# A change to a kernel

A Trainium2 kernel in Tile for eight cores. Each change is traced through the code before it is run; then its result is given, and at the end why.

## The inputs

From the reference program:

~~~python
D_MODEL = 1024
BATCH = 1
SEQ = 512
DEPTH = 2
GRID_W = 64
CTX_LEN = 256
D_FF = ((8 * D_MODEL // 3 + 255) // 256) * 256
HALF_STEP = 0.5
N_MOD = 9
RMS_EPS = 1e-6
NEG_INF = -1e30
CONV_CH = D_MODEL // 4
CONV_K = 3
POOL_CH = D_MODEL // 4
POOL_WINDOWS = (2, 4, 8, 16)
POOL_GROUP = POOL_CH // 4
NA_HEAD_DIM = 64
NA_CH = D_MODEL // 2
NA_HEADS = NA_CH // NA_HEAD_DIM
NA_KH_MAX = 8
NA_KW = 16
NA_QC = 16
NA_KB = NA_QC + NA_KW - 1
D_MIX = CONV_CH + POOL_CH + NA_CH
OFF_B = CONV_CH
OFF_C = 2 * CONV_CH
OFF_P = 3 * CONV_CH
OFF_Q = 3 * CONV_CH + POOL_CH
OFF_K = OFF_Q + NA_CH
OFF_V = OFF_K + NA_CH
D_IN = OFF_V + NA_CH
kernel_name = 'hybrid_conv_pool_neighbourhood_macaron_dit'
_drawn_inputs = setup_float32
def setup_float32(seed: int = 0) -> dict:
    key = jax.random.key(0)
    ks = jax.random.split(key, 16)
    f32 = jnp.float32
    nrm = lambda k, shape, s: jax.random.normal(k, shape, f32) * s
    return {
        'x': nrm(ks[0], (BATCH, SEQ, D_MODEL), 1.0),
        'c': nrm(ks[1], (BATCH, D_MODEL), 1.0),
        'ctx': nrm(ks[2], (BATCH, CTX_LEN, D_MODEL), 1.0),
        'c_ctx': nrm(ks[3], (D_MODEL,), 1.0),
        'w_mod': nrm(ks[4], (DEPTH, D_MODEL, N_MOD * D_MODEL), 0.5 * D_MODEL ** -0.5),
        'b_mod': nrm(ks[5], (DEPTH, N_MOD * D_MODEL), 0.01),
        'norm_g': 1.0 + nrm(ks[6], (DEPTH, 3, D_MODEL), 0.02),
        'ffn_w_in': nrm(ks[7], (DEPTH, 2, D_MODEL, 2 * D_FF), D_MODEL ** -0.5),
        'ffn_w_out': nrm(ks[8], (DEPTH, 2, D_FF, D_MODEL), D_FF ** -0.5),
        'w_in': nrm(ks[9], (DEPTH, D_MODEL, D_IN), D_MODEL ** -0.5),
        'conv_w': nrm(ks[10], (DEPTH, CONV_K, CONV_CH), CONV_K ** -0.5),
        'pool_w': nrm(ks[11], (DEPTH, len(POOL_WINDOWS), POOL_GROUP, POOL_GROUP), POOL_GROUP ** -0.5),
        'pool_scale': 1.0 + nrm(ks[12], (DEPTH, POOL_CH), 0.1),
        'rpb': nrm(ks[13], (DEPTH, NA_HEADS, 2 * NA_KH_MAX - 1, 2 * NA_KW - 1), 0.1),
        'w_out': nrm(ks[14], (DEPTH, D_MIX, D_MODEL), D_MIX ** -0.5),
        'final_g': 1.0 + nrm(ks[15], (D_MODEL,), 0.02),
    }
def setup_float32(seed=0):
    import zlib
    import numpy as np
    out = dict(_drawn_inputs(seed))
    spreads = {}
    factors = {'b_mod': 3.664, 'norm_g': 4.777, 'pool_scale': 10.053, 'rpb': 55.624, 'final_g': 8.216}
    for name, (base, spread) in spreads.items():
        noise = np.random.default_rng([zlib.crc32(name.encode()), seed]).standard_normal(out[name].shape)
        drawn = base * np.exp(spread * noise) if base else spread * noise
        out[name] = __import__('jax').numpy.asarray(drawn.astype(out[name].dtype))
    for name, factor in factors.items():
        out[name] = (out[name] * factor).astype(out[name].dtype)
    return out
def setup_inputs():
    return {k: jnp.asarray(v).astype(jnp.bfloat16) for k, v in setup_float32(0).items()}
~~~

## The kernel

This version passes the check below. Parts that the changes do not touch are left out, as marked.

~~~python
import ml_dtypes
import numpy as np
import concourse.bass as bass
from concourse import mybir
BF = mybir.dt.bfloat16
F32 = mybir.dt.float32
I32 = mybir.dt.int32
ACT = mybir.ActivationFunctionType
ALU = mybir.AluOpType
AXL = mybir.AxisListType
R8 = ("core_a", "core_b", "hbm")
D = 1024
FF = 352
KT = ((0, 128), (128, 128), (256, 96))
EPS = 1e-6
NEG = -1e30
MAGIC = 0x5F3759DF
BLOCKS = ((0, 1), (0, 1, 2), (1, 2, 3), (2, 3))
OFF_Q, OFF_K, OFF_V = 1024, 1536, 2048
GROUPS = [list(range(8))]
def input_shard_spec():
    return {
        "x": (None, R8, None),
        "ctx": (None, R8, None),
        "ffn_w_out": (None, None, R8, None),
        "conv_w": (None, None, R8),
        "rpb": (None, R8, None, None),
        "pool_w": (None, ("core_a", "core_b"), "hbm", None),
        "pool_scale": (None, ("core_a", "core_b")),
    }
def pool_matrix(n, w):
    t = np.arange(n)
    left = w // 2
    lo = np.clip(t - left, 0, n)
    hi = np.clip(t + w - left, 0, n)
    tp = t[:, None]
    m = ((tp >= lo) & (tp < hi)) / (hi - lo)[None, :]
    return m - np.eye(n)
# ... lines 39 to 66 left out
    eps = np.full((128, 32), EPS * D / 64 - hi)
# ... lines 68 to 70 left out
class Kernel:
    def __init__(self, tc, ins, outs):
        self.tc, self.nc, self.ins, self.out = tc, tc.nc, ins, outs[0]
        self.sem_next = 0
    def send(self, dst, src, **pattern):
        cc = self.cc
        sem = cc.sems[self.sem_next]
        self.sem_next += 1
        inc = cc.remote_dma_broadcast_einops(dst[:], src[:], remote_sem=sem, **pattern)
        cc.wait_inc(sem, inc, acquire=[dst[:]])
    def no_dep(self, later, earlier):
        for a in later:
            for b in earlier:
                self.tc.declare_no_dep(a.ins, b.ins, reason="disjoint parts of one tile")
    def gather(self, dst, src):
        self.send(dst, src, repeat="R p f -> S p R f")
    def alltoall(self, dst, src):
        self.send(dst, src, rearrange="R p S f -> S p R f")
    def load(self, out, in_, eng=None, after=None):
        d = (eng or self.nc.sync).dma_start(out=out, in_=in_)
        if after is not None:
            self.tc.add_manual_dep(
                d.ins, after.ins.name,
                mybir.DependencyInfo(mybir.DependencyClass.Sync, mybir.DependencyReason.DATA),
                reason="paced load")
        return d
    def plan(self, key, cost, out, in_):
        self.queue.append((key, cost, out, in_))
    def pop(self, budget):
        self.credit = min(self.credit + budget, 2.4) if budget else 0.0
        while self.queue and self.credit >= self.queue[0][1] - 0.3:
            self.credit -= self.pop1()
    def pop1(self):
        key, cost, out, in_ = self.queue.pop(0)
        self.load(out, in_, after=self.mark)
        return cost
    def need(self, key):
        while any(q[0] == key for q in self.queue):
            self.pop1()
    def modulation(self, wm, ntile, bias, land, name):
        nc = self.nc
        ps = self.pss.tile([128, 16, 2], F32, name="ps_mod", tag="S")
        for t in range(ntile):
            for j in range(8):
                nc.tensor.matmul(
                    ps[:, t, :], lhsT=wm[:, j, t * 128 : (t + 1) * 128], rhs=self.sc[:, j],
                    start=(j == 0), stop=(j == 7),
                )
        mine = self.res.tile([128, ntile * 2], F32, name=f"mod_{name}")
        self.mark = nc.vector.tensor_tensor(
            mine[:].rearrange("p (t v) -> p t v", v=2), ps[:, :ntile, :],
            bias[:].unsqueeze(2).to_broadcast([128, ntile, 2]), ALU.add,
        )
        self.gather(land, mine)
    v3 = staticmethod(lambda ap: ap.rearrange("p (m t) -> p m t", t=32))
    @staticmethod
    def per_m(ap):
        return ap.unsqueeze(2).to_broadcast([128, 8, 32])
    def square(self, s):
        sq = self.tmp.tile([128, 256], BF, name="sq")
        self.nc.scalar.activation(sq[:], self.x[s][:], ACT.Square)
        self.sq[s] = sq
    def mean_square(self, ss, s):
        nc, sq = self.nc, self.sq[s]
        nc.tensor.matmul(ss, lhsT=self.ones, rhs=self.eps, start=True, stop=False)
        for m in range(8):
            nc.tensor.matmul(ss, lhsT=self.ones, rhs=sq[:, m * 32 : (m + 1) * 32], start=False, stop=(m == 7))
    def rsqrt(self, ss, n, mid=None):
        nc = self.nc
        y = self.tmp.tile([128, 96], F32, name="rs0")
        nc.vector.tensor_scalar(y[:, :n].bitcast(I32), ss.bitcast(I32), -0.5, float(MAGIC), ALU.mult, ALU.add)
        if mid:
            mid()
        for it in range(2):
            a = self.tmp.tile([128, 96], F32, name="rsa")
            nc.vector.scalar_tensor_tensor(a[:, :n], y[:, :n], -0.5, y[:, :n], ALU.mult, ALU.mult)
            b = self.tmp.tile([128, 96], F32, name="rsb")
            nc.vector.tensor_tensor(b[:, :n], a[:, :n], ss, ALU.mult)
            y2 = self.tmp.tile([128, 96], F32, name=f"rs{it + 1}")
            nc.vector.scalar_tensor_tensor(y2[:, :n], b[:, :n], 1.5, y[:, :n], ALU.add, ALU.mult)
            y = y2
        return y
    def rstd(self, s, mid=None):
        ss = self.pss.tile([128, 32], F32, name="ps_ss", tag="S")
        self.mean_square(ss[:], s)
        return self.rsqrt(ss[:], 32, mid)[:, :32].unsqueeze(1).to_broadcast([128, 8, 32])
    def b1(self, s, part=3):
        nc, land, x = self.nc, self.yland[s], self.x[s]
        if part & 1:
            t1 = self.tmp.tile([128, 4, 256], BF, name="t1")
            nc.vector.tensor_tensor(t1[:], land[:, 0:4, :], land[:, 4:8, :], ALU.add)
            t2 = self.t2 = self.tmp.tile([128, 2, 256], BF, name="t2")
            nc.vector.tensor_tensor(t2[:], t1[:, 0:2, :], t1[:, 2:4, :], ALU.add)
        if part & 2:
            t2 = self.t2
            t3 = self.tmp.tile([128, 256], F32, name="t3", bufs=1)
            nc.vector.tensor_tensor(t3[:], t2[:, 0, :], t2[:, 1, :], ALU.add)
            nc.vector.tensor_tensor(x[:], x[:], t3[:], ALU.add)
    def b1_pe(self, s):
        nc, land, x = self.nc, self.yland[s], self.x[s]
        ps = self.psy.tile([128, 256], F32, name="ps_sum", tag="Y")
        for r in range(8):
            nc.tensor.matmul(ps[:], lhsT=self.ident, rhs=land[:, r, :], start=(r == 0), stop=(r == 7))
        nc.vector.tensor_tensor(x[:], x[:], ps[:], ALU.add)
        self.square(s)
    def b2(self, s, l, n, eng=None, mid=None):
        nc, x, v3 = self.nc, self.x[s], self.v3
        xs = self.tmp.tile([128, 256], F32, name="xs")
        (eng or nc.gpsimd).tensor_tensor(v3(xs[:]), v3(x[:]), self.per_m(self.G[l, n, s]), ALU.mult)
        rb = self.rstd(s, mid)
        hs = self.tmp.tile([128, 256], F32, name="hs")
        nc.vector.tensor_tensor(v3(hs[:]), v3(xs[:]), rb, ALU.mult)
        h = self.tmp.tile([128, 256], BF, name=f"h{s}")
        nc.vector.tensor_tensor(v3(h[:]), v3(hs[:]), self.per_m(self.shift[l, n, s]), ALU.add)
        self.gather(self.hland[s], h)
    def b2_ss(self, s):
        ss = self.pss.tile([128, 32], F32, name="ps_ss", tag="S")
        self.mean_square(ss[:], s)
        ms = self.ms[s] = self.tmp.tile([128, 32], F32, name="ms")
        self.nc.vector.tensor_copy(ms[:], ss[:])
    def pool_norm(self, s, g):
        x, v3, pool = self.x[s], self.v3, self.nc.gpsimd
        ms = self.ms[s]
        new = lambda name: self.tmp.tile([128, 32], F32, name=name, bufs=1)
        xs = self.tmp.tile([128, 256], F32, name="xs")
        pool.tensor_tensor(v3(xs[:]), v3(x[:]), self.per_m(g), ALU.mult)
        y = new("pr0")
        pool.tensor_scalar(y[:].bitcast(I32), ms[:].bitcast(I32), -0.5, float(MAGIC), ALU.mult, ALU.add)
        for it in range(2):
            a, b, c, y2 = new("pra"), new("prb"), new("prc"), new(f"pr{it + 1}")
            pool.tensor_tensor(a[:], y[:], y[:], ALU.mult)
            pool.tensor_tensor(b[:], a[:], ms[:], ALU.mult)
            pool.tensor_scalar(c[:], b[:], -0.5, 1.5, ALU.mult, ALU.add)
            pool.tensor_tensor(y2[:], c[:], y[:], ALU.mult)
            y = y2
        return xs, y[:].unsqueeze(1).to_broadcast([128, 8, 32])
    def b2_pool(self, s, l, n, pre=None):
        v3, pool = self.v3, self.nc.gpsimd
        xs, rb = pre or self.pool_norm(s, self.G[l, n, s])
        hs = self.tmp.tile([128, 256], F32, name="hs")
        pool.tensor_tensor(v3(hs[:]), v3(xs[:]), rb, ALU.mult)
        h = self.tmp.tile([128, 256], BF, name=f"h{s}")
        pool.tensor_tensor(v3(h[:]), v3(hs[:]), self.per_m(self.shift[l, n, s]), ALU.add)
        self.gather(self.hland[s], h)
    def y_store(self, y, ps, mp, i, gate, eng):
        eng = bool(eng)
        dst = y[:].rearrange("p S (m t) -> p m S t", t=32)[:, 2 * mp + i]
        src = ps[:, i, :].rearrange("p (S t) -> p S t", t=32)
        sc = gate[:, 2 * mp + i : 2 * mp + i + 1]
        if eng:
            self.mark = self.nc.vector.tensor_scalar(dst, src, sc, None, ALU.mult)
        else:
            self.mark = self.nc.scalar.activation(dst, src, ACT.Copy, scale=sc)
        for other, mp2, e in self.stored:
            if mp2 != mp and e != eng:
                self.no_dep([self.mark], [other])
        self.stored.append((self.mark, mp, eng))
        return self.mark
    def ffn(self, s, l, n, vec=(), loads=(1.1, 1.1, 1.1, 1.1)):
        nc = self.nc
        w1, w2 = self.w1[l, n], self.w2[l, n]
        gate = self.gate[l, 2 * n, s]
        land = self.hland[s][:].rearrange("p R (m t) -> p R m t", t=32)
        g = self.gpool.tile([128, 3, 256], BF, name="g")
        for kt, (o, sz) in enumerate(KT):
            ps = self.psa.tile([128, 2, 256], F32, name="ps_ab", tag="A")
            for half in range(2):
                for m in range(8):
                    c0 = half * FF + o
                    nc.tensor.matmul(ps[:sz, half, :], lhsT=w1[:, m, c0 : c0 + sz], rhs=land[:, :, m, :], start=(m == 0), stop=(m == 7))
            th = self.tmp.tile([128, 256], F32, name="th")
            self.mark = nc.scalar.activation(th[:sz, :], ps[:sz, 0, :], ACT.Tanh, scale=0.5)
            u = self.tmp.tile([128, 256], F32, name="u")
            nc.vector.scalar_tensor_tensor(u[:sz, :], th[:sz, :], 1.0, ps[:sz, 0, :], ALU.add, ALU.mult)
            nc.vector.tensor_tensor(g[:sz, kt, :], u[:sz, :], ps[:sz, 1, :], ALU.mult)
            self.pop(loads[kt])
            yield
        def mm(ps, i, m, kt):
            sz = KT[kt][1]
            return nc.tensor.matmul(ps[:, i, :], lhsT=w2[:sz, kt, m * 128 : (m + 1) * 128], rhs=g[:sz, kt, :],
                             start=(i == 0 and kt == 0), stop=(i == 1 and kt == 2))
        y = self.ypool.tile([128, 8, 256], BF, name=f"y{s}", tag="y", bufs=2)
        late = self.pss.tile([128, 4, 256], F32, name="ps_y2", tag="S")
        pss = [self.psy.tile([128, 2, 256], F32, name="ps_y", tag="Y")[:] for _ in range(2)] + [late[:, 0:2], late[:, 2:4]]
        for mp in range(3):
            for i in range(2):
                for kt in range(2):
                    mm(pss[mp], i, 2 * mp + i, kt)
        yield
        for mp in range(4):
            mms = [mm(pss[mp], i, 2 * mp + i, kt) for i in range(2) for kt in ((2,) if mp < 3 else range(3))]
            if mp == 3:
                self.no_dep(mms, stores)
            stores = [self.y_store(y, pss[mp], mp, i, gate, 2 * mp + i in vec) for i in range(2)]
            if mp == 1:
                yield
        self.stored.clear()
        self.alltoall(self.yland[s], y)
        self.pop(loads[3])
        yield
    def token_major(self, s, engs):
        land = self.hland[s][:].rearrange("p R (m t) -> p R m t", t=32)
        hb = self.gpool.tile([128, 8, 2, 128], BF, name="hb", bufs=2)
        for b in range(2):
            src = land[:, 4 * b : 4 * b + 4] if s == 2 else land[:, :, :, 16 * b : 16 * b + 16]
            engs[b].tensor_copy(hb[:, :, b, :].rearrange("p m (r c) -> p r m c", c=32 if s == 2 else 16), src)
        return hb
    def p_hb(self, s, engs):
        self.hb[s] = self.token_major(s, engs)
    def p_qk(self, s, l, kv_only=False):
        nc = self.nc
        w = self.win[l]
        land = self.hland[s][:].rearrange("p R (m t) -> p R m t", t=32)
        ps = self.psa.tile([128, 2, 256], F32, name="ps_in", tag="A")
        for m in range(8):
            nc.tensor.matmul(ps[:, 0, :], lhsT=w[:, m, 0:128], rhs=land[:, :, m, :], start=(m == 0), stop=(m == 7))
        kcopy = lambda: nc.vector.tensor_copy(self.k[s][0:64, :], ps[64:128, 0, :])
        if s != 0:
            kcopy()
        if not kv_only:
            if s == 2:
                nc.scalar.activation(self.q[s][0:64, :], ps[0:64, 0, :], ACT.Copy, scale=0.125)
            else:
                nc.scalar.activation(
                    self.q[s][0:64, :].rearrange("p (b r c) -> p r b c", b=2, c=16),
                    ps[0:64, 0, :].rearrange("p (r b c) -> p r b c", b=2, c=16), ACT.Copy, scale=0.125)
        return kcopy
    def p_gates(self, s, l):
        nc = self.nc
        w = self.win[l]
        land = self.hland[s][:].rearrange("p R (m t) -> p R m t", t=32)
        ps = self.psa.tile([128, 2, 256], F32, name="ps_in", tag="A")
        for m in range(8):
            nc.tensor.matmul(ps[:96, 1, :], lhsT=w[:, m, 128:224], rhs=land[:, :, m, :], start=(m == 0), stop=(m == 7))
        cs = self.tmp.tile([32, 256], F32, name="cs")
        nc.scalar.activation(cs[:], ps[64:96, 1, :], ACT.Copy)
        if s == 2:
            bt, ut = self.bC[:], self.uC[:, 1:257]
        else:
            bt = self.bX[:].rearrange("p (r c) -> p r c", c=64)[:, :, 32 * s : 32 * s + 32]
            ut = self.uX[:, 1:513].rearrange("p (r c) -> p r c", c=64)[:, :, 32 * s : 32 * s + 32]
        v = (lambda ap: ap) if s == 2 else (lambda ap: ap.rearrange("p (r c) -> p r c", c=32))
        nc.scalar.activation(bt, v(ps[32:64, 1, :]), ACT.Copy)
        ucopy = lambda: nc.vector.tensor_tensor(ut, v(ps[0:32, 1, :]), v(cs[:]), ALU.mult)
        if s != 0:
            ucopy()
        return ucopy
    def p_vals(self, s, l):
        nc, hb, w = self.nc, self.hb.pop(s), self.win[l]
        pv = self.psy.tile([128, 2, 96], F32, name="ps_vp", tag="Y")
        for b in range(2):
            for m in range(8):
                nc.tensor.matmul(pv[:, b, :], lhsT=hb[:, m, b, :], rhs=w[:, m, 224:320], start=(m == 0), stop=(m == 7))
        self.mark = nc.scalar.activation(self.vp[s][:], pv[:], ACT.Copy)
        self.pop(1.5)
    def conv(self, l, u, b, n, dst):
        nc = self.nc
        ps = self.psy.tile([128, 512], F32, name="ps_cv", tag="Y")
        for t in range(3):
            nc.tensor.matmul(ps[:32, :n], lhsT=self.cdiag[l][:, t * 32 : (t + 1) * 32], rhs=u[:, t : t + n], start=(t == 0), stop=(t == 2))
        for o, v in dst:
            nc.vector.tensor_tensor(o, v(ps[:32, :n]), v(b[:]), ALU.mult)
    def conv_x(self, l):
        nat = lambda s: (lambda ap: ap.rearrange("p (r c) -> p r c", c=64)[:, :, 32 * s : 32 * s + 32])
        self.conv(l, self.uX, self.bX, 512, [
            (self.mix[s][96:128, :].rearrange("p (r c) -> p r c", c=32), nat(s)) for s in range(2)])
    def soft_a(self, S, L):
        nc = self.nc
        mx = self.tmp.tile([128, 1], F32, name="mx")
        nc.vector.tensor_reduce(mx[:], S[:, :L], AXL.X, ALU.max, negate=True)
        p = self.tmp.tile([128, 640], BF, name="p")
        sm = self.tmp.tile([128, 1], F32, name="sm")
        nc.scalar.activation(p[:, :L], S[:, :L], ACT.Exp, bias=mx[:], accum_out=sm[:])
        return p, sm, L
    def soft_b(self, st):
        nc = self.nc
        p, sm, L = st
        ri = self.tmp.tile([128, 1], F32, name="ri")
        nc.vector.reciprocal(ri[:], sm[:])
        pn = self.tmp.tile([128, 640], BF, name="pn")
        nc.vector.tensor_scalar(pn[:, :L], p[:, :L], ri[:], None, ALU.mult)
        return pn
    def transpose_p(self, pn, nt, whole=False):
        nc = self.nc
        tp = self.psa.tile([128, 5, 128], BF, name="ps_t", tag="A")
        for i in range(nt):
            nc.tensor.transpose(tp[:, i, :], pn[:, i * 128 : (i + 1) * 128], self.ident)
        pt = self.tmp.tile([128, 5, 128], BF, name="pt")
        h = nt if whole else nt // 2
        nc.scalar.activation(pt[:, :h, :], tp[:, :h, :], ACT.Copy)
        if h < nt:
            nc.vector.tensor_copy(pt[:, h:nt, :], tp[:, h:nt, :])
        return pt
    def values(self, out_ps, pt, values):
        for i, v in enumerate(values):
            self.nc.tensor.matmul(out_ps, lhsT=v, rhs=pt[:, i, :], start=(i == 0), stop=(i == len(values) - 1))
    def c_scores(self):
        S = self.pss.tile([128, 2, 512], F32, name="ps_S", tag="S")
        for b in range(2):
            self.nc.tensor.matmul(S[:, b, 0:256], lhsT=self.q[2][:, b * 128 : (b + 1) * 128], rhs=self.k[2][:], start=True, stop=True)
        return [(S[:, b, :], 256) for b in range(2)]
    def c_transposes(self, st):
        nc = self.nc
        tp = self.psa.tile([128, 4, 128], BF, name="ps_t", tag="A")
        for b in range(2):
            for i in range(2):
                nc.tensor.transpose(tp[:, 2 * b + i, :], st[b][:, i * 128 : (i + 1) * 128], self.ident)
        pt = self.tmp.tile([128, 5, 128], BF, name="pt")
        nc.scalar.activation(pt[:, :4, :], tp[:], ACT.Copy)
        return [pt[:, 0:2, :], pt[:, 2:4, :]]
    def c_mix(self, pts):
        nc, mix = self.nc, self.mix[2]
        pp = self.psy.tile([128, 256], F32, name="ps_pool", tag="Y")
        for b in range(2):
            nc.tensor.matmul(pp[:96, :], lhsT=self.vp[2][:, b, :], rhs=self.ptab[:, 2048 + b * 256 : 2048 + (b + 1) * 256], start=(b == 0), stop=(b == 1))
        nc.scalar.activation(mix[64:96, :], pp[64:96, :], ACT.Copy)
        ops = self.psy.tile([128, 2, 128], F32, name="ps_o", tag="Y")
        for b in range(2):
            self.values(ops[:96, b, :], pts[b], [self.vp[2][:, i, :] for i in range(2)])
        nc.scalar.activation(mix[0:64, :], ops[0:64, :, :].rearrange("p b q -> p (b q)"), ACT.Copy)
    def mix_out(self, s, l, vec=True):
        nc, gate = self.nc, self.gate[l, 1, s]
        y = self.ypool.tile([128, 8, 256], BF, name=f"y{s}", tag="y", bufs=2)
        if s == 1:
            late = self.pss.tile([128, 4, 256], F32, name="ps_y2", tag="S")
        for mp in range(4):
            if s == 1 and mp > 1:
                ps = late[:, 2 * mp - 4 : 2 * mp - 2]
            else:
                pool, tag = ((self.psy, "Y"), (self.psa, "A"))[mp % 2 if s != 1 else 0]
                ps = pool.tile([128, 2, 256], F32, name="ps_yo", tag=tag)[:]
# ... lines 402 to 411 left out
    def x_scores(self, l, j):
# ... lines 413 to 415 left out
        L = 128 * len(blocks)
        S = self.pss.tile([128, 2, 512], F32, name="ps_S", tag="S")
# ... lines 418 to 435 left out
    def x_tr(self, j, pn):
        return self.transpose_p(pn, len(BLOCKS[j]) + 2, j == 3)
    def x_values(self, j, pt):
        blocks = BLOCKS[j]
        sj, bj = divmod(j, 2)
        vals = [self.vp[b // 2][:, b % 2, :] for b in blocks] + [self.vp[2][:, i, :] for i in range(2)]
        self.pop(1.0)
        ops = self.psy.tile([128, 128], F32, name="ps_o", tag="Y")
        self.values(ops[:96, :], pt, vals)
        mv = self.mix[sj][0:64, :].rearrange("p (r c) -> p r c", c=32)[:, :, 16 * bj : 16 * bj + 16]
        self.nc.scalar.activation(mv, ops[0:64, :].rearrange("p (r c) -> p r c", c=16), ACT.Copy)
    def x_pool(self, s):
        nc = self.nc
        pp = self.psy.tile([128, 256], F32, name="ps_pool", tag="Y")
        for b in range(4):
            nc.tensor.matmul(pp[:96, :], lhsT=self.vp[b // 2][:, b % 2, :], rhs=self.ptab[:, b * 512 + s * 256 : b * 512 + (s + 1) * 256], start=(b == 0), stop=(b == 3))
        nc.scalar.activation(self.mix[s][64:96, :], pp[64:96, :], ACT.Copy)
    def load_ffn(self, l, n):
        ins, res, pid = self.ins, self.res, self.pid
        key = f"ffn{l}{n}"
        w1 = self.w1[l, n] = res.tile([128, 8, 2 * FF], BF, name=f"w1_{l}{n}", tag="wmB" if (l, n) == (1, 1) else f"w1_{l}{n}")
        w2 = self.w2[l, n] = res.tile([128, 3, D], BF, name=f"w2_{l}{n}")
        src = ins["ffn_w_in"][l, n].rearrange("(m p) f -> p m f", p=128)
        for half in range(2):
# ... lines 460 to 465 left out
    def load_win(self, l):
        ins, pid = self.ins, self.pid
        w = self.win[l] = self.res.tile([128, 8, 320], BF, name=f"win{l}")
        src = ins["w_in"][l].rearrange("(m p) f -> p m f", p=128)
        for c0, n, o in ((0, 64, OFF_Q), (64, 64, OFF_K), (128, 32, 0), (160, 32, 256), (192, 32, 512), (224, 64, OFF_V), (288, 32, 768)):
            self.plan(f"win{l}", n / 90, w[:, :, c0 : c0 + n], src[:, :, bass.ds(pid * n + o, n)])
    def load_mixer(self, l):
        nc, ins, res, pid = self.nc, self.ins, self.res, self.pid
        key = f"mix{l}"
        wo = self.wo[l] = res.tile([128, D], BF, name=f"wo{l}")
        pw = res.tile([64, 32], BF, name=f"pw{l}")
        wp = res.tile([64, D], BF, name=f"wp{l}", tag="wp")
        psc = res.tile([64, 1], BF, name=f"psc{l}")
        cwb = res.tile([32, 3], BF, name=f"cwb{l}")
        cd = self.cdiag[l] = res.tile([32, 96], BF, name=f"cdiag{l}")
# ... lines 481 to 486 left out
        def fold():
            self.need(key)
            for t in range(3):
                nc.vector.tensor_tensor(cd[:, t * 32 : (t + 1) * 32], self.ident[0:32, 0:32], cwb[:, t : t + 1].to_broadcast([32, 32]), ALU.mult)
            psf = res.tile([64, 1], F32, name=f"pscf{l}")
            nc.scalar.activation(psf[:], psc[:], ACT.Copy)
            ps = res.tile([64, 32], BF, name=f"pws{l}")
            nc.scalar.activation(ps[:], pw[:], ACT.Copy, scale=psf[:])
            self.pws[l] = ps
        def fold1():
            ps = self.pws[l]
            pp = self.pss.tile([128, 2, 512], F32, name="ps_wp", tag="S")
            for hf in range(2):
                nc.tensor.matmul(pp[0:32, hf, :], lhsT=ps[:], rhs=wp[:, hf * 512 : (hf + 1) * 512], start=True, stop=True)
            nc.scalar.activation(wo[64:96, :], pp[0:32].rearrange("p h f -> p (h f)"), ACT.Copy)
        self.fold[l], self.fold[l, 1] = fold, fold1
    def load_bias(self, l):
        nc, res = self.nc, self.res
        key = f"bias{l}"
        raw = res.tile([128, 8, 48], BF, name=f"rawb{l}", tag="rawb")
        toe = nc.dram_tensor(f"rpb_toe{l}", [16, 15 * 48], BF)
# ... lines 508 to 510 left out
        bias = self.bias[l] = res.tile([128, 1280], BF, name=f"bias{l}", tag="late" if l else "bias0")
        def build():
            self.need(key)
            n = 0
            for j, blocks in enumerate(BLOCKS):
                for b in blocks:
                    nc.vector.tensor_tensor(
                        bias[:, n * 128 : (n + 1) * 128].rearrange("p (i k) -> p i k", k=16),
                        raw[:, :, 16 * (b - j + 1) : 16 * (b - j + 2)],
                        self.mask[:, n, :].unsqueeze(1).to_broadcast([128, 8, 16]), ALU.add)
                    n += 1
        self.build_bias[l] = build
    def run(self):
        tc = self.tc
        engines = {mybir.EngineType.PE, mybir.EngineType.Activation, mybir.EngineType.DVE, mybir.EngineType.SP, mybir.EngineType.Pool}
        with (
            tc.sbuf_pool(name="res", bufs=1) as self.res,
            tc.sbuf_pool(name="tmp", bufs=2) as self.tmp,
            tc.sbuf_pool(name="gp", bufs=2) as self.gpool,
            tc.sbuf_pool(name="yp", bufs=1) as self.ypool,
            tc.psum_pool(name="psa", bufs=2) as self.psa,
            tc.psum_pool(name="psy", bufs=2) as self.psy,
            tc.psum_pool(name="pss", bufs=2) as self.pss,
            tc.manual_schedule(engines=engines),
        ):
            self.body()
    def load_wmod(self, i):
        l, base, n = self.spans[i]
        ins, pid, res = self.ins, self.pid, self.res
        wm = res.tile([128, 8, n * 128], BF, name=f"wm{i}", tag="wmA" if i == 0 else "wmB")
        src = ins["w_mod"][l].rearrange("(p j) f -> p j f", j=8)
        step = 4 if i == 0 else 2
        for j in range(0, 8, step):
            self.plan(f"wm{i}", 0.1 * n * step, wm[:, j : j + step, :], src[:, j : j + step, bass.ds(pid * (n * 128) + base, n * 128)])
        bm = res.tile([128, n], BF, name=f"bm{i}")
        self.plan(f"wm{i}", 0.2, bm[:], ins["b_mod"][l, bass.ds(pid * (n * 128) + base, n * 128)].rearrange("(t p) -> p t", p=128))
        self.wms.append((wm, bm))
    def use_mod(self, i):
# ... lines 549 to 551 left out
        for a, n in enumerate({0: [0], 1: [1, 2], 2: [0, 1, 2]}[i]):
            b = 24 * a
            g1 = res.tile([128, 2, 8], F32, name=f"G{l}{n}")
            ga = res.tile([128, 2, 8], F32, name=f"ga{l}{n}")
            for vec in (1, 0):
                nc.vector.scalar_tensor_tensor(g1[:, vec, :], v[:, b + 8 : b + 16, vec], 1.0, self.ng[:, 3 * l + n, :], ALU.add, ALU.mult)
            for vec in (1, 0):
                nc.vector.tensor_scalar(ga[:, vec, :], v[:, b + 16 : b + 24, vec], 1.0 if n == 1 else 0.25, None, ALU.mult)
            for s in range(3):
                self.G[l, n, s] = g1[:, s // 2, :]
                self.shift[l, n, s] = v[:, b : b + 8, s // 2]
                self.gate[l, n, s] = ga[:, s // 2, :]
    @staticmethod
    def weave(gen, acts=None):
        for i, _ in enumerate(gen, 1):
            for a in (acts or {}).get(i, ()):
                a()
    def body(self):
# ... lines 570 to 572 left out
        ptab_d = nc.inline_tensor(ptab)
        self.w1, self.w2, self.win, self.wo, self.cdiag, self.bias, self.pws = {}, {}, {}, {}, {}, {}, {}
        self.G, self.shift, self.gate, self.sq, self.fold, self.build_bias = {}, {}, {}, {}, {}, {}
        self.stored, self.credit, self.queue, self.mark, self.wms, self.ms, self.hb = [], 0.0, [], None, [], {}, {}
        self.spans = ((0, 0, 3), (0, 3072, 6), (1, 0, 9))
        pid = self.pid = nc.sync.partition_id()
        self.grp = pid // 2
        hland = self.hland = [res.tile([128, 8, 256], BF, name=f"hland{s}") for s in range(3)]
        yland = self.yland = [res.tile([128, 8, 256], BF, name=f"yland{s}") for s in range(3)]
        mland = self.mland = [res.tile([128, 8, 2 * n], F32, name=f"mland{n}") for n in (3, 6, 9)]
        fland = [yland[2], hland[2]]
        cc = res.tile([128, 2, 8], BF, name="cc")
        self.load(cc[:, 0, :], ins["c"][0].rearrange("(p j) -> p j", j=8), nc.scalar)
        self.load(cc[:, 1, :], ins["c_ctx"].rearrange("(p j) -> p j", j=8), nc.scalar)
        xin = res.tile([64, D], BF, name="xin", tag="wp")
        ctxin = res.tile([32, D], BF, name="ctxin", tag="rawb")
        cst = self.cst = res.tile([128, 576], BF, name="cst")
        gin = res.tile([56, 128], BF, name="gin")
# ... lines 591 to 599 left out
        self.pop(1.0)
        self.ident, self.ones, self.eps, self.anti = cst[:, 0:128], cst[:, 128:256], cst[:, 256:288], cst[:, 288:416]
        self.mask = cst[:, 416:576].rearrange("p (n k) -> p n k", k=16)
        self.q = [res.tile([128, 256], BF, name=f"q{s}") for s in range(3)]
        self.k = [res.tile([128, 256], BF, name=f"k{s}") for s in range(3)]
        self.vp = [res.tile([128, 2, 96], BF, name=f"vp{s}") for s in range(3)]
        self.mix = [res.tile([128, 256], BF, name=f"mix{s}") for s in range(3)]
        self.uX = res.tile([32, 514], BF, name="uX")
        self.uC = res.tile([32, 258], BF, name="uC")
        self.bX = res.tile([32, 512], F32, name="bX")
        self.bC = res.tile([32, 256], F32, name="bC")
        zp = res.tile([1, 128], BF, name="zp")
# ... lines 612 to 617 left out
        th = res.tile([128, 16], F32, name="cth")
        ccf = cc[:].rearrange("p v j -> p (v j)")
        nc.scalar.activation(th[:], ccf, ACT.Tanh, scale=0.5)
        sc2 = res.tile([128, 16], F32, name="sc2")
        nc.vector.scalar_tensor_tensor(sc2[:], th[:], 1.0, ccf, ALU.add, ALU.mult)
        sc = res.tile([128, 2, 8], BF, name="sc")
        nc.vector.tensor_scalar(sc[:].rearrange("p v j -> p (v j)"), sc2[:], 0.5, None, ALU.mult)
        self.sc = sc[:].rearrange("p v j -> p j v")
        self.x = [res.tile([128, 256], F32, name=f"x{s}") for s in range(3)]
        v3 = self.v3
        tp = self.psa.tile([128, 8, 32], BF, name="ps_x", tag="A")
        for m in range(8):
            nc.tensor.transpose(tp[:, m, :], ctxin[:, m * 128 : (m + 1) * 128], self.ident[0:32, 0:32])
        nc.vector.tensor_copy(v3(self.x[2][:]), tp[:])
        self.square(2)
        tp = self.psa.tile([128, 8, 64], BF, name="ps_x", tag="A")
        for m in range(8):
            nc.tensor.transpose(tp[:, m, :], xin[:, m * 128 : (m + 1) * 128], self.ident[0:64, 0:64])
        for s in range(2):
            nc.scalar.activation(v3(self.x[s][:]), tp[:, :, s * 32 : (s + 1) * 32], ACT.Copy)
            self.square(s)
        ssc = self.pss.tile([128, 32], F32, name="ps_ss", tag="S")
        self.mean_square(ssc[:], 2)
        ngf = res.tile([128, 7, 8], F32, name="ngf")
        self.ng = ngf[:]
        xr3 = res.tile([128, 3, 256], F32, name="xr3", tag="late")
        xr = [xr3[:, s, :] for s in range(3)]
        with tc.collective(
            replica_groups=GROUPS,
            shared_outs=[t[:] for t in (*hland, *yland, *mland)],
            sems=38,
        ) as self.cc:
            wms, weave, ffn, b1, b2 = self.wms, self.weave, self.ffn, self.b1, self.b2
            def with_mod():
                self.modulation(wms[0][0], 3, wms[0][1], mland[0], "a")
                gt = self.psa.tile([128, 56], BF, name="ps_g", tag="A")
                nc.tensor.transpose(gt[:], gin[:], self.ident[0:56, 0:56])
                nc.vector.tensor_copy(ngf[:].rearrange("p n m -> p (n m)"), gt[:])
            rs = self.rsqrt(ssc[:], 32, with_mod)
            ssx = self.pss.tile([128, 64], F32, name="ps_ssx", tag="S")
            for s in range(2):
                self.mean_square(ssx[:, 32 * s : 32 * s + 32], s)
            nc.vector.tensor_tensor(v3(xr[2]), v3(self.x[2][:]), rs[:, :32].unsqueeze(1).to_broadcast([128, 8, 32]), ALU.mult)
            self.pop(2.0)
            self.load_wmod(1)
            rpb_pad = nc.dram_tensor("rpb_pad", [1, 1088], BF)
# ... lines 664 to 670 left out
            self.ptab = res.tile([128, 2560], BF, name="ptab")
# ... lines 672 to 676 left out
            for s in (2, 0, 1):
                if s == 0:
                    rs = self.rsqrt(ssx[:], 64)
                    for i in range(2):
                        nc.vector.tensor_tensor(v3(xr[i]), v3(self.x[i][:]), rs[:, 32 * i : 32 * i + 32].unsqueeze(1).to_broadcast([128, 8, 32]), ALU.mult)
                hs = self.tmp.tile([128, 256], F32, name="hs")
                nc.vector.tensor_tensor(v3(hs[:]), v3(xr[s]), self.per_m(self.G[0, 0, s]), ALU.mult)
                h = self.tmp.tile([128, 256], BF, name=f"h{s}")
                self.mark = nc.vector.tensor_tensor(v3(h[:]), v3(hs[:]), self.per_m(self.shift[0, 0, s]), ALU.add)
                self.gather(hland[s], h)
                if s == 2:
                    self.pop(1.0)
            self.need("ffn00")
            def mod(i, name):
                self.need(f"wm{i}")
                self.modulation(wms[i][0], self.spans[i][2], wms[i][1], mland[i], name)
            A = lambda f, *a: (lambda: f(*a))
            def slack(s, l, n, extra=()):
                e = dict(extra)
                return {
                    1: e.get(1, ()),
                    2: [A(b1, s, 1), *e.get(2, ())],
                    3: [*e.get(3, ()), A(b1, s, 2), A(self.square, s)],
                    4: e.get(4, ()),
                    5: e.get(5, ()),
                    6: [A(self.b2_ss, s), *e.get(6, ()), A(self.b2_pool, s, l, n)],
                }
# ... lines 704 to 736 left out
            self.mix_out(2, 0)
            s3 = self.mixer_x(0, s0, None, A(pe, 2), A(self.b2_pool_all, 2, 0, 2))
            s3 = self.soft_b(s3)
            self.need("ffn01")
            weave(ffn(2, 0, 1), {
                1: [A(pe, 0), lambda: self.x_values(3, self.x_tr(3, s3)), A(b2, 0, 0, 2)],
                2: [A(self.mix_out, 1, 0)], 6: [A(b1, 1), A(sq, 1)]})
            weave(ffn(0, 0, 1), slack(2, 1, 0, {1: [A(self.b2_ss, 1), A(self.b2_pool, 1, 0, 2)], 2: [A(mod, 2, "c")], 6: [A(self.use_mod, 2)]}))
            self.load_ffn(1, 1)
            self.need("ffn10")
            weave(ffn(1, 0, 1), slack(0, 1, 0))
            weave(ffn(2, 1, 0), slack(1, 1, 0, {1: [fold[1]], 3: [fold[1, 1]]}))
            weave(ffn(0, 1, 0), slack(2, 1, 1, {5: [bias[1]]}))
            weave(ffn(1, 1, 0, (2, 3, 6, 7), (1.1, 1.1, 0.0, 0.0)), {2: [A(b1, 0)], 3: [A(sq, 0)], 4: [A(self.b2_early, 0, 1, 1)], 6: [A(self.b2_late, 0, 1, 1)]})
            qk(2, 1, True)
            self.p_hb(2, (nc.vector, nc.vector))
            vals(2, 1)
            pe(1)
            self.warm(3)
            b2(1, 1, 1, None, hb0)
            k0 = qk(0, 1)
            u0 = gates(0, 1)
# ... lines 759 to 764 left out
            self.warm(3)
            s3 = self.mixer_x(1, s0, None, lambda: None, lambda: None)
            pe(0)
            s3 = self.soft_b(s3)
            self.warm(3)
            b2(0, 1, 2)
            self.x_values(3, self.x_tr(3, s3))
            self.mix_out(1, 1)
            self.warm(3)
            self.need("ffn11")
            weave(ffn(0, 1, 1), {1: [A(b1, 1)], 2: [A(sq, 1)], 3: [A(b2, 1, 1, 2)]})
            weave(ffn(1, 1, 1, (2, 3, 6, 7)), {2: [A(b1, 0, 1)], 3: [A(b1, 0, 2), A(sq, 0)]})
            self.final_pool(0)
            b1(1)
            sq(1)
            self.final(1)
        ov = self.out[0].rearrange("(r s t) (a f) -> s a t r f", r=8, s=2, a=4)
        for s in range(2):
            for a in range(4):
                (nc.sync, nc.scalar)[a % 2].dma_start(out=ov[s, a], in_=fland[s][32 * a : 32 * a + 32, :, :])
    def warm(self, n):
        ps = self.psa.tile([128, 512], F32, name="ps_w", tag="A")
        for _ in range(n):
            self.nc.tensor.matmul(ps[:], lhsT=self.ones, rhs=self.cst[:, 0:512], start=True, stop=True)
    def hbc(self):
        self.hb[2] = self.token_major(2, (self.nc.gpsimd, self.nc.gpsimd))
    def mixer_x(self, l, s0, done0, c1, c2):
        sa = self.soft_a
        self.p_hb(1, (self.nc.vector, self.nc.gpsimd))
        self.p_qk(1, l)
        self.p_gates(1, l)
# ... lines 796 to 817 left out
        self.x_values(2, p2)
        return s3
    def b2_early(self, s, l, n):
        self.b2_ss(s)
        self.pre = self.pool_norm(s, self.G[l, n, s])
    def b2_late(self, s, l, n):
        self.b2_pool(s, l, n, self.pre)
    def b2_pool_all(self, s, l, n):
        self.b2_ss(s)
        self.b2_pool(s, l, n)
    def final(self, s):
        nc, v3 = self.nc, self.v3
        xs = self.tmp.tile([128, 256], F32, name="xs")
        nc.vector.tensor_tensor(v3(xs[:]), v3(self.x[s][:]), self.per_m(self.ng[:, 6, :]), ALU.mult)
        self.final_out(s, xs, self.rstd(s), nc.vector)
    def final_pool(self, s):
        self.b2_ss(s)
        xs, rb = self.pool_norm(s, self.ng[:, 6, :])
        self.final_out(s, xs, rb, self.nc.gpsimd)
    def final_out(self, s, xs, rb, eng):
        nc = self.nc
        oc = self.tmp.tile([128, 2, 4, 32], BF, name="finc")
        rv = rb.rearrange("p (a h) t -> p h a t", h=2)
        xv = xs[:].rearrange("p (a h t) -> p h a t", h=2, t=32)
        for h in range(2):
            eng.tensor_tensor(oc[:, h], xv[:, h], rv[:, h], ALU.mult)
        tp = self.psa.tile([128, 2, 128], BF, name="ps_f", tag="A")
        for h in range(2):
            nc.tensor.transpose(tp[:, h, :], oc[:, h].rearrange("p a t -> p (a t)"), self.ident)
        ot = self.tmp.tile([128, 256], BF, name="fint")
        nc.scalar.activation(ot[:], tp[:].rearrange("p h f -> p (h f)"), ACT.Copy)
        self.gather((self.yland[2], self.hland[2])[s], ot)
def kernel(tc, ins, outs):
    Kernel(tc, ins, outs).run()
~~~

## The check

Each version is built for the chip and then run in the instruction-level simulator with its race detector on. The run must end, and the outputs must be finite and agree with the reference within bounds. A version can fail by a data race, a semaphore race, a deadlock, NaN or inf, wrong values, a read of memory that it has not written, or a refusal by the build. The simulator fills memory that was never written with NaN and refuses most reads of bytes that still belong to an earlier tile. Tile gives a tile its slot at its first write; tiles of one tag take their slots in the order in which the code first writes them, while other ready work may be reordered; a deadlock over slots is found when the kernel is built.

## Change 1, to the kernel above

~~~diff
--- before.py
+++ after.py
@@ -212,10 +212,10 @@
         h = self.tmp.tile([128, 256], BF, name=f"h{s}")
         pool.tensor_tensor(v3(h[:]), v3(hs[:]), self.per_m(self.shift[l, n, s]), ALU.add)
         self.gather(self.hland[s], h)
-    def y_store(self, y, ps, mp, i, gate, eng):
+    def y_store(self, y, ps, mp, i, gate, eng, T=32):
         eng = bool(eng)
-        dst = y[:].rearrange("p S (m t) -> p m S t", t=32)[:, 2 * mp + i]
-        src = ps[:, i, :].rearrange("p (S t) -> p S t", t=32)
+        dst = y[:].rearrange("p S (m t) -> p m S t", t=T)[:, 2 * mp + i]
+        src = ps[:, i, : 8 * T].rearrange("p (S t) -> p S t", t=T)
         sc = gate[:, 2 * mp + i : 2 * mp + i + 1]
         if eng:
             self.mark = self.nc.vector.tensor_scalar(dst, src, sc, None, ALU.mult)
@@ -226,30 +226,32 @@
                 self.no_dep([self.mark], [other])
         self.stored.append((self.mark, mp, eng))
         return self.mark
-    def ffn(self, s, l, n, vec=(), loads=(1.1, 1.1, 1.1, 1.1)):
-        nc = self.nc
+    def ffn(self, s, l, n, vec=(), loads=(1.1, 1.1, 1.1, 1.1), half=None):
+        nc = self.nc
+        T, t0 = (32, 0) if half is None else (16, 16 * half)
+        N = 8 * T
         w1, w2 = self.w1[l, n], self.w2[l, n]
         gate = self.gate[l, 2 * n, s]
-        land = self.hland[s][:].rearrange("p R (m t) -> p R m t", t=32)
+        land = self.hland[s][:].rearrange("p R (m t) -> p R m t", t=32)[:, :, :, t0 : t0 + T]
         g = self.gpool.tile([128, 3, 256], BF, name="g")
         for kt, (o, sz) in enumerate(KT):
             ps = self.psa.tile([128, 2, 256], F32, name="ps_ab", tag="A")
-            for half in range(2):
+            for ab in range(2):
                 for m in range(8):
-                    c0 = half * FF + o
-                    nc.tensor.matmul(ps[:sz, half, :], lhsT=w1[:, m, c0 : c0 + sz], rhs=land[:, :, m, :], start=(m == 0), stop=(m == 7))
+                    c0 = ab * FF + o
+                    nc.tensor.matmul(ps[:sz, ab, :N], lhsT=w1[:, m, c0 : c0 + sz], rhs=land[:, :, m, :], start=(m == 0), stop=(m == 7))
             th = self.tmp.tile([128, 256], F32, name="th")
-            self.mark = nc.scalar.activation(th[:sz, :], ps[:sz, 0, :], ACT.Tanh, scale=0.5)
+            self.mark = nc.scalar.activation(th[:sz, :N], ps[:sz, 0, :N], ACT.Tanh, scale=0.5)
             u = self.tmp.tile([128, 256], F32, name="u")
-            nc.vector.scalar_tensor_tensor(u[:sz, :], th[:sz, :], 1.0, ps[:sz, 0, :], ALU.add, ALU.mult)
-            nc.vector.tensor_tensor(g[:sz, kt, :], u[:sz, :], ps[:sz, 1, :], ALU.mult)
+            nc.vector.scalar_tensor_tensor(u[:sz, :N], th[:sz, :N], 1.0, ps[:sz, 0, :N], ALU.add, ALU.mult)
+            nc.vector.tensor_tensor(g[:sz, kt, :N], u[:sz, :N], ps[:sz, 1, :N], ALU.mult)
             self.pop(loads[kt])
             yield
         def mm(ps, i, m, kt):
             sz = KT[kt][1]
-            return nc.tensor.matmul(ps[:, i, :], lhsT=w2[:sz, kt, m * 128 : (m + 1) * 128], rhs=g[:sz, kt, :],
+            return nc.tensor.matmul(ps[:, i, :N], lhsT=w2[:sz, kt, m * 128 : (m + 1) * 128], rhs=g[:sz, kt, :N],
                              start=(i == 0 and kt == 0), stop=(i == 1 and kt == 2))
-        y = self.ypool.tile([128, 8, 256], BF, name=f"y{s}", tag="y", bufs=2)
+        y = self.ypool.tile([128, 8, N], BF, name=f"y{s}", tag="y", bufs=2)
         late = self.pss.tile([128, 4, 256], F32, name="ps_y2", tag="S")
         pss = [self.psy.tile([128, 2, 256], F32, name="ps_y", tag="Y")[:] for _ in range(2)] + [late[:, 0:2], late[:, 2:4]]
         for mp in range(3):
@@ -261,11 +263,11 @@
             mms = [mm(pss[mp], i, 2 * mp + i, kt) for i in range(2) for kt in ((2,) if mp < 3 else range(3))]
             if mp == 3:
                 self.no_dep(mms, stores)
-            stores = [self.y_store(y, pss[mp], mp, i, gate, 2 * mp + i in vec) for i in range(2)]
+            stores = [self.y_store(y, pss[mp], mp, i, gate, 2 * mp + i in vec, T) for i in range(2)]
             if mp == 1:
                 yield
         self.stored.clear()
-        self.alltoall(self.yland[s], y)
+        self.alltoall(self.yland[s][:, :, 8 * t0 : 8 * t0 + N], y)
         self.pop(loads[3])
         yield
     def token_major(self, s, engs):
@@ -580,7 +582,7 @@
         hland = self.hland = [res.tile([128, 8, 256], BF, name=f"hland{s}") for s in range(3)]
         yland = self.yland = [res.tile([128, 8, 256], BF, name=f"yland{s}") for s in range(3)]
         mland = self.mland = [res.tile([128, 8, 2 * n], F32, name=f"mland{n}") for n in (3, 6, 9)]
-        fland = [yland[2], hland[2]]
+        fland = [yland[2], hland[2], yland[0]]
         cc = res.tile([128, 2, 8], BF, name="cc")
         self.load(cc[:, 0, :], ins["c"][0].rearrange("(p j) -> p j", j=8), nc.scalar)
         self.load(cc[:, 1, :], ins["c_ctx"].rearrange("(p j) -> p j", j=8), nc.scalar)
@@ -645,7 +647,7 @@
         with tc.collective(
             replica_groups=GROUPS,
             shared_outs=[t[:] for t in (*hland, *yland, *mland)],
-            sems=38,
+            sems=40,
         ) as self.cc:
             wms, weave, ffn, b1, b2 = self.wms, self.weave, self.ffn, self.b1, self.b2
             def with_mod():
@@ -773,15 +775,16 @@
             self.warm(3)
             self.need("ffn11")
             weave(ffn(0, 1, 1), {1: [A(b1, 1)], 2: [A(sq, 1)], 3: [A(b2, 1, 1, 2)]})
-            weave(ffn(1, 1, 1, (2, 3, 6, 7)), {2: [A(b1, 0, 1)], 3: [A(b1, 0, 2), A(sq, 0)]})
-            self.final_pool(0)
-            b1(1)
-            sq(1)
-            self.final(1)
-        ov = self.out[0].rearrange("(r s t) (a f) -> s a t r f", r=8, s=2, a=4)
-        for s in range(2):
+            weave(ffn(1, 1, 1, (2, 3, 6, 7), half=0), {4: [A(b1, 0)]})
+            weave(ffn(1, 1, 1, (2, 3, 6, 7), half=1), {1: [A(self.final, 0, fland[0])], 3: [A(self.tail_sum, 1, 0)], 4: [A(self.final, 1, fland[1], 0)]})
+            self.tail_sum(1, 1)
+            self.final(1, fland[2], 1)
+        ov = self.out[0].rearrange("(r s h t) (a f) -> s h a t r f", r=8, s=2, h=2, a=4)
+        for i, (s, half) in enumerate(((0, None), (1, 0), (1, 1))):
+            T = 32 if half is None else 16
+            o = self.out[0].rearrange("(r s t) (a f) -> s a t r f", r=8, s=2, a=4)[s] if half is None else ov[s, half]
             for a in range(4):
-                (nc.sync, nc.scalar)[a % 2].dma_start(out=ov[s, a], in_=fland[s][32 * a : 32 * a + 32, :, :])
+                (nc.sync, nc.scalar)[a % 2].dma_start(out=o[a], in_=fland[i][T * a : T * a + T, :, :])
     def warm(self, n):
         ps = self.psa.tile([128, 512], F32, name="ps_w", tag="A")
         for _ in range(n):
@@ -825,27 +828,36 @@
     def b2_pool_all(self, s, l, n):
         self.b2_ss(s)
         self.b2_pool(s, l, n)
-    def final(self, s):
-        nc, v3 = self.nc, self.v3
-        xs = self.tmp.tile([128, 256], F32, name="xs")
-        nc.vector.tensor_tensor(v3(xs[:]), v3(self.x[s][:]), self.per_m(self.ng[:, 6, :]), ALU.mult)
-        self.final_out(s, xs, self.rstd(s), nc.vector)
-    def final_pool(self, s):
-        self.b2_ss(s)
-        xs, rb = self.pool_norm(s, self.ng[:, 6, :])
-        self.final_out(s, xs, rb, self.nc.gpsimd)
-    def final_out(self, s, xs, rb, eng):
-        nc = self.nc
-        oc = self.tmp.tile([128, 2, 4, 32], BF, name="finc")
-        rv = rb.rearrange("p (a h) t -> p h a t", h=2)
-        xv = xs[:].rearrange("p (a h t) -> p h a t", h=2, t=32)
-        for h in range(2):
-            eng.tensor_tensor(oc[:, h], xv[:, h], rv[:, h], ALU.mult)
+    def tail_sum(self, s, half=None, pe=True):
+        nc = self.nc
+        T, t0 = (32, 0) if half is None else (16, 16 * half)
+        x = self.v3(self.x[s][:])[:, :, t0 : t0 + T]
+        land = self.yland[s][:, :, 8 * t0 : 8 * t0 + 8 * T]
+        ps = self.psy.tile([128, 256], F32, name="ps_sum", tag="Y")
+        for r in range(8):
+            nc.tensor.matmul(ps[:, : 8 * T], lhsT=self.ident, rhs=land[:, r, :], start=(r == 0), stop=(r == 7))
+        nc.vector.tensor_tensor(x, x, ps[:, : 8 * T].rearrange("p (m t) -> p m t", t=T), ALU.add)
+    def final(self, s, dst, half=None):
+        nc = self.nc
+        T, t0 = (32, 0) if half is None else (16, 16 * half)
+        P = 4 * T
+        x = self.v3(self.x[s][:])[:, :, t0 : t0 + T]
+        sq = self.tmp.tile([128, 8, 4, T], BF, name="sq4", tag="t1")
+        nc.scalar.activation(sq[:], x.unsqueeze(2).to_broadcast([128, 8, 4, T]), ACT.Square)
+        oc = self.tmp.tile([128, 2, 4, T], BF, name="finc")
+        nc.vector.tensor_tensor(
+            oc[:].rearrange("p h a t -> p a h t"), x.rearrange("p (a h) t -> p a h t", h=2),
+            self.ng[:, 6, :].rearrange("p (a h) -> p a h", h=2).unsqueeze(3).to_broadcast([128, 4, 2, T]), ALU.mult)
+        ss = self.pss.tile([128, 1], F32, name="ps_ss", tag="S")
+        nc.tensor.matmul(ss[:P], lhsT=self.ones[:, :P], rhs=self.eps[:, 0:1], start=True, stop=False)
+        for m in range(8):
+            nc.tensor.matmul(ss[:P], lhsT=sq[:, m].rearrange("p a t -> p (a t)"), rhs=self.ones[:, 0:1], start=False, stop=(m == 7))
         tp = self.psa.tile([128, 2, 128], BF, name="ps_f", tag="A")
         for h in range(2):
-            nc.tensor.transpose(tp[:, h, :], oc[:, h].rearrange("p a t -> p (a t)"), self.ident)
+            nc.tensor.transpose(tp[:P, h, :], oc[:, h].rearrange("p a t -> p (a t)"), self.ident)
+        rs = self.rsqrt(ss[:], 1)
         ot = self.tmp.tile([128, 256], BF, name="fint")
-        nc.scalar.activation(ot[:], tp[:].rearrange("p h f -> p (h f)"), ACT.Copy)
-        self.gather((self.yland[2], self.hland[2])[s], ot)
+        nc.scalar.activation(ot[:P], tp[:P].rearrange("p h f -> p (h f)"), ACT.Copy, scale=rs[:P, 0:1])
+        self.gather(dst[:P], ot[:P])
 def kernel(tc, ins, outs):
     Kernel(tc, ins, outs).run()
~~~

### Trace

1. The diff, hunk by hunk.
- `y_store` gains `T`; `dst` and `src` use `t=T` and `: 8 * T`.
- `ffn` gains `half`; `T`, `t0`, `N`; `land` is sliced on tokens; PSUM tags A, Y, S are written on `:N`.
- `y` (tag "y") becomes `[128, 8, N]`; `alltoall` targets a slice of `yland[s]`.
- `fland` gains `yland[0]`.
- `sems` goes from 38 to 40.
- The tail runs `ffn(1, 1, 1)` in two halves, with `tail_sum` and three `final` calls.
- The output DMAs go from 8 to 12.
- New `tail_sum` (tag Y); new `final` (`sq4` on tag "t1", `finc`, `ps_ss` on tag S, `ps_f` on tag A, `rsqrt`, `fint`); `final_pool` and `final_out` are removed.

2. Does `half=None` alter earlier calls? T=32, t0=0, N=256, so every slice is the full range. The inner loop variable is renamed `ab` and no longer shadows `half`. These calls compute as before.

3. `ffn` with `half=1`: t0=16, N=128. `land[:, :, m, :]` is `[128, 8, 16]`, 128 columns, equal to `ps[:sz, ab, :N]`. `th`, `u` and `g` are written on `:N` and read on `:N`. In `mm`, i=0 writes columns 0..127 and i=1 columns 256..383 of one 2 KiB bank; `start=(i == 0 and kt == 0)` clears the bank's bits once, so i=1, kt=0 overwrites and later kt add. `y` is `[128, 8, 128]`, and `dst` for m=7 is `[128, 8, 16]`, matching `src`. All eight m are stored, so `y` is fully written.

4. Do the two halves overlap in `yland[1]`? Half 0 lands in columns 0:128, half 1 in 128:256, each in (m, t16) order. `tail_sum(1, 0)` reads 0:128 and `tail_sum(1, 1)` reads 128:256, each after its `cc.wait_inc(sem, inc, acquire=[dst[:]])`. `x` is `[128, 8, 16]` at tokens t0.., and the PSUM view is `(m t)` with t=16. One input is in PSUM, which is legal for VectorE.

5. Semaphores. The old tail had one alltoall for s=1 and two gathers, three sends. The new tail has two alltoalls and three gathers, five sends. `sem_next` rises by 2, and 38+2 = 40.

6. Tag S slots, `bufs=2`. In the half=1 call `ffn` yields after kt 0, 1, 2 (1 to 3), after the first `mm` block (4), after mp 1 (5) and at the end (6). Action 1, `final(0, ...)`, writes `ss` while the `late` of half 0 is complete in program order. At action 4 `late` of half 1 is already written (mp=2 in the first block) and stays live; `final(1, fland[1], 0)` needs the other slot, held by the `ss` of action 1, whose readers precede it. Two live tiles, two slots. Tag Y: `ps_sum` at action 3 is written and read before both `ps_y` tiles are first written. Tag A: `ps_f` sits between `ps_ab` tiles whose readers come earlier. No cycle over slots.

7. The `y` tag, `bufs=2`: y0, then half 0, then half 1. Half 1 reuses the slot of y0 after its alltoall. That closes.

8. `b1(0)` at action 4 of half 0 updates `x[0]`; `final(0, fland[0])` then squares `x` itself with `ACT.Square`, so the removed `sq(0)` and `sq(1)` are not needed. `sq4` is 8·4·32·2 = 2048 B, the same as `t1` at 4·256·2 = 2048 B.

9. `final(0, yland[2])`: T=32, P=128. `ss = self.pss.tile([128, 1], ...)`. The eps matmul has `lhsT=self.ones[:, :128]`, output on 128 partitions; eight more add `sq[:, m]` as `[128, 128]`. Row (a, t) holds the sum for token t, the same row order as `tp[:P, h, :]`. `self.rsqrt(ss[:], 1)` reads 128 partitions, all written. This call is clean.

10. `final(1, hland[2], 0)`: T=16, P=64. Writers of `ss`:
`nc.tensor.matmul(ss[:P], lhsT=self.ones[:, :P], ...)` and `nc.tensor.matmul(ss[:P], lhsT=sq[:, m]...)` with `lhsT` `[128, 64]`. Only partitions 0..63 are written. The reader is `rs = self.rsqrt(ss[:], 1)`, not `ss[:P]`. Inside, `nc.vector.tensor_scalar(y[:, :n].bitcast(I32), ss.bitcast(I32), ...)` reads all 128 partitions, and `tensor_tensor(b[:, :n], a[:, :n], ss, ALU.mult)` reads them twice more. Who writes partitions 64..127 under this tile? No instruction does. The Trainium skill, page "PSUM — Partial Sum Buffer", states that a first matmul clears only status bits over the quadrants it writes and that unwritten bytes keep their old data. By step 6 the slot is the one last used by the `ss` of `final(0)`, which wrote column 0 on all 128 partitions. So partitions 64..127 still hold that earlier tile's bytes, and the simulator refuses such a read. That `scale=rs[:P, 0:1]` uses only rows 0..63 does not help, since the read occurs first.

11. The third call, `final(1, yland[0], 1)`, repeats the same read with P=64, on a slot that held an earlier S tile.

12. Other operands in `final` for P=64. `tp[:P, h, :]` is written by the transpose of `[128, 64]` and read on `[:P]`; `ot[:P]` is written and gathered on `[:P]`. The transposes write 128 bf16 elements at unit step. The ScalarE copy with a pointer `scale` has the form used in `y_store`. The input of the square has three free dims; for the `oc` product each view has three free dims. The Trainium skill gives an operand as a 4-D layout, so these fit.

13. Remote writes into reused landings. `yland[0]` was last read by `b1(0)` in half 0; the gather into it follows the half-1 alltoall, which needs every peer's `y` stores, issued on VectorE after that core's `b1(0)` in part (`vec` = 2, 3, 6, 7). `yland[1]` half 0 is written after `hland[1]` arrives, which each peer sends after its `b1(1)`. `hland[2]` served as a landing at this point already, and its last readers, `qk(2, 1, True)` and `p_hb(2)`, lie many collectives earlier. How the collective treats partial slices of `shared_outs` the Trainium skill does not say; lines of `mix_out` and `mixer_x` are left out and do not decide this.

14. Output DMAs. For i=1, `ov[1, 0][a]` is `[16, 8, 256]` and the source is `hland[2][16a : 16a+16]`; a=3 ends at partition 64, within the gathered `[:64]`. Rows are r·64 + s·32 + h·16 + t, so the three groups are disjoint and cover 512 rows.

15. Weighing. Semaphore count, slots, shapes and output indices close. A refusal of sliced collective destinations at build is possible but not shown by any printed line. The read in step 10 is certain on every schedule: the second `final` call reads PSUM partitions 64..127 of `ss` that this tile never wrote and that still hold an earlier tile's data. The forecast is a failure by that read.

Verdict before the run: it reads memory that it has not written, or goes out of bounds (chance of passing: 6 in 100).

### Result

The version read memory that it had not written, or went out of bounds.

~~~text
concourse.bass_interp.WorkerFailure: Worker process crashed during simulation: 1 (exit code 1), 2 (exit code 1), 3 (exit code 1), 4 (exit code 1), 5 (exit code 1), 6 (exit code 1), 7 (exit code 1), 8 (exit code 1)
Worker 1 raised RuntimeError: Attempt to read data for psum tensor ps_ss_3281 (id: 181) accessed memory that's potentially conflicting with
- ps_ss_3176 (line 851, id: 173)
~~~

## Trying a fix

Step 10 found this: ps_ss_3281 is the ss of a P=64 call, and ps_ss_3176 (line 851) the earlier ss whose bytes remain on partitions 64..127. The repair must bound every rsqrt operand, since slicing only ss[:P] would mismatch its y, a and b. Step 11's call shares it.

~~~diff
--- before.py
+++ after.py
@@ -136,17 +136,17 @@
         for m in range(8):
             nc.tensor.matmul(ss, lhsT=self.ones, rhs=sq[:, m * 32 : (m + 1) * 32], start=False, stop=(m == 7))
-    def rsqrt(self, ss, n, mid=None):
+    def rsqrt(self, ss, n, mid=None, P=128):
         nc = self.nc
         y = self.tmp.tile([128, 96], F32, name="rs0")
-        nc.vector.tensor_scalar(y[:, :n].bitcast(I32), ss.bitcast(I32), -0.5, float(MAGIC), ALU.mult, ALU.add)
+        nc.vector.tensor_scalar(y[:P, :n].bitcast(I32), ss.bitcast(I32), -0.5, float(MAGIC), ALU.mult, ALU.add)
         if mid:
             mid()
         for it in range(2):
             a = self.tmp.tile([128, 96], F32, name="rsa")
-            nc.vector.scalar_tensor_tensor(a[:, :n], y[:, :n], -0.5, y[:, :n], ALU.mult, ALU.mult)
+            nc.vector.scalar_tensor_tensor(a[:P, :n], y[:P, :n], -0.5, y[:P, :n], ALU.mult, ALU.mult)
             b = self.tmp.tile([128, 96], F32, name="rsb")
-            nc.vector.tensor_tensor(b[:, :n], a[:, :n], ss, ALU.mult)
+            nc.vector.tensor_tensor(b[:P, :n], a[:P, :n], ss, ALU.mult)
             y2 = self.tmp.tile([128, 96], F32, name=f"rs{it + 1}")
-            nc.vector.scalar_tensor_tensor(y2[:, :n], b[:, :n], 1.5, y[:, :n], ALU.add, ALU.mult)
+            nc.vector.scalar_tensor_tensor(y2[:P, :n], b[:P, :n], 1.5, y[:P, :n], ALU.add, ALU.mult)
             y = y2
         return y
@@ -856,5 +856,5 @@
         for h in range(2):
             nc.tensor.transpose(tp[:P, h, :], oc[:, h].rearrange("p a t -> p (a t)"), self.ident)
-        rs = self.rsqrt(ss[:], 1)
+        rs = self.rsqrt(ss[:P], 1, P=P)
         ot = self.tmp.tile([128, 256], BF, name="fint")
         nc.scalar.activation(ot[:P], tp[:P].rearrange("p h f -> p (h f)"), ACT.Copy, scale=rs[:P, 0:1])
~~~

With P=64 every operand of rsqrt now covers partitions 0..63, which the nine matmuls write, and the ScalarE scale reads rs on the same rows. Other callers keep P=128. No tile, slot or semaphore is added. The remaining risk is a fault that the crash hid in the last sends: the gathers of 64 partitions, above all into yland[0], or the twelve output DMAs. Their order and indices close, so a pass is likely. Chance of passing: 87 in 100.

The patched version passed the check.

The run confirms the cause and the patch in the build and the simulator (the patched version was not run on a chip). The patch cures the fault: `rsqrt` reads only rows that the matmuls wrote, in both half calls. It adds no order and gives up neither an overlap nor a part of the change. A caller must now keep the slice `ss[:P]` and the argument `P=P` in step. The third call's read was never reported alone.

## Why change 1 failed

The deciding rule comes from the check: the simulator refuses a read of bytes that still belong to an earlier tile. In the kernel before the change `rsqrt` was safe because `mean_square` uses the full `lhsT=self.ones`, which writes 128 partitions.

Only the checker objects. The Trainium skill, page "VectorE: DVE Perf Modes", states that each partition lane is independent, with no cross-lane path, and `scale=rs[:P, 0:1]` uses rows 0..63 alone, so stale rows would not reach the output (not run on a chip).

The trace in hindsight. Step 10 decided it. Step 6 took the second `ss` to reuse the slot of the first, and the message supports that. The repeat of the read in step 11 was not reached as a separate report; the patch bounds it too, and the patched version passes. The pass settles the doubt of steps 13 and 15 for the build and the simulator: sliced destinations in `alltoall` and `gather` are accepted. It also bears out the 40 semaphores of step 5.

To carry over. When a change narrows the partitions that matmuls write in a PSUM tile (`ss[:P]`), check at each value of P that every reader of that tile, helper arguments such as `rsqrt(ss[:], 1)` included, stays within the partitions that instructions have written in that tile.
